# A change to a kernel

A Trainium2 kernel in raw Bass. Each change is traced through the code before it is run; then its result is given, and at the end why.

## The inputs

From the reference program:

~~~python
D_MODEL = 1024
BATCH = 1
SEQ = 256
DEPTH = 2
M_HEADS = 4
M_HEAD_DIM = 128
M_WIDTH = M_HEADS * M_HEAD_DIM
M_CONV = 4
M_CHUNK = 128
M_INIT = -1e30
ROPE_DIM = 64
ROPE_THETA = 10000.0
S_HEADS = 8
S_HEAD_DIM = ROPE_DIM
S_WIDTH = S_HEADS * S_HEAD_DIM
S_KV_RANK = 256
IDX_HEADS = 4
IDX_DIM = ROPE_DIM
IDX_TOPK_MAX = 256
S_QBLOCK = 64
DA_HEADS = 4
DA_HEAD_DIM = ROPE_DIM
DA_V_DIM = 2 * DA_HEAD_DIM
DA_WIDTH = DA_HEADS * DA_V_DIM
DA_QBLOCK = 128
N_BRANCH = 3
BRANCH_WIDTH = 512
FF_DIM = ((8 * D_MODEL + 3 * 256 - 1) // (3 * 256)) * 256
EPS = 1e-6
_SEG_SIZES = (
    2 * M_WIDTH,
    M_WIDTH,
    M_WIDTH,
    2 * M_HEADS,
    S_WIDTH,
    S_KV_RANK,
    IDX_HEADS * IDX_DIM,
    IDX_DIM,
    IDX_HEADS,
    2 * DA_HEADS * DA_HEAD_DIM,
    2 * DA_HEADS * DA_HEAD_DIM,
    DA_WIDTH,
    N_BRANCH * D_MODEL,
)
IN_COLS = sum(_SEG_SIZES)
RET_HEADS = 4
RET_QK_DIM = D_MODEL // RET_HEADS
RET_V_DIM = 2 * RET_QK_DIM
RET_V_TOTAL = RET_HEADS * RET_V_DIM
def setup_inputs(seed=0):
    out = dict(first_inputs(seed))
    for name, value in second_inputs(seed + 1).items():
        if name != "x":
            out[name + "_2"] = value
    return out
def setup_inputs(seed=0):
    import zlib
    import numpy as np
    out = dict(_drawn_inputs(seed))
    spreads = {}
    factors = {'b_gate': 2.691,
     'dsa_kv_norm_g': 3.349,
     'dsa_q_norm_g': 3.19,
     'dsa_k_norm_g': 8.0,
     'norm_ffn0_2': 3.4,
     'norm_final_2': 22.844,
     'norm_mix0_2': 4.488,
     'norm_mix1_2': 8.0,
     'norm_ffn1_2': 64.0}
    for name, (base, spread) in spreads.items():
        noise = np.random.default_rng([zlib.crc32(name.encode()), seed]).standard_normal(out[name].shape)
        drawn = base * np.exp(spread * noise) if base else spread * noise
        out[name] = __import__('jax').numpy.asarray(drawn.astype(out[name].dtype))
    for name, factor in factors.items():
        out[name] = (out[name] * factor).astype(out[name].dtype)
    return out
~~~

## The kernel

This version passes the check below. Parts that the changes do not touch are left out, as marked.

~~~python
import math
from contextlib import ExitStack
import numpy as np
import concourse.bass as bass
from concourse import mybir
F32 = mybir.dt.float32
F32R = mybir.dt.float32r
I32 = mybir.dt.int32
ALU = mybir.AluOpType
ACT = mybir.ActivationFunctionType
AX = mybir.AxisListType
P = 128
# ... lines 13 to 16 left out
DEPTH = 2
HALF = 512
# ... lines 19 to 54 left out
G_MIX, G_FFN, G_CB, G_CW, G_MN, G_KV, G_DO = 0, 16, 32, 48, 112, 120, 124
# ... lines 56 to 60 left out
        self.name, self.sem = name, sem
# ... lines 62 to 67 left out
        self.eng, self.name = eng, name
        self.points, self.at_point = points, {}
    def next(self, sig, n=1):
        sig.seen[self.name] = sig.seen.get(self.name, 0) + n
        return sig.seen[self.name]
    def latest(self, sig):
        return sig.marked
    def point(self, name, sig):
        i = self.at_point[name, sig.name] = self.at_point.get((name, sig.name), -1) + 1
        return self.points[name][i][sig.name]
def build(nc, a, out):
    ctx = ExitStack()
    with ctx:
# ... lines 81 to 86 left out
        qk_gain = sb("qk_gain", [P, 4, DEPTH, HD])
        gateb = sb("gateb", [M_HEADS, DEPTH * 2])
        bgate = sb("bgate", [DEPTH * 6, HALF])
# ... lines 90 to 109 left out
        lam = sb("lam", [P, 4, 2 * DEPTH])
        dgain = sb("dgain", [P, DEPTH])
# ... lines 112 to 126 left out
        with ExitStack() as mixers:
# ... lines 128 to 138 left out
            lamv = pbuf[:, 1, :].rearrange("p (l a d) -> p l a d", l=DEPTH, a=4)
# ... lines 140 to 156 left out
        oT_low = overlay("oT_low", 56 * K, [P, 2 * KT, SEQ], F32R)
# ... lines 158 to 184 left out
        dve_freed = signal("dve_emptied")
        high_made = signal("weights_high")
# ... lines 187 to 189 left out
        low_made = signal("weights_low")
# ... lines 191 to 214 left out
        mrg_dve = signal("merged")
# ... lines 216 to 247 left out
        def group_units(i, groups):
            up = (2 if groups[i][1] == HALF else 1) if i < len(groups) else 0
            return up, groups[i - 1][1] // 256 if i else 0
# ... lines 251 to 254 left out
        groups1 = [(512 * i, 512) for i in range(5)] + [(2560, 256)]
        groups2 = [(512 * i, 512) for i in range(7)]
        block = ctx.enter_context(nc.Block())
        @block.tensor
        def _(eng):
# ... lines 260 to 308 left out
            def hand(ins, b, who):
# ... lines 310 to 312 left out
                last[b] = [(act_freed if who == "act" else dve_freed, sig.marked)]
# ... lines 314 to 317 left out
            def point(name):
                points.setdefault(name, []).append(
                    {act_freed.name: for_act.marked, dve_freed.name: for_dve.marked})
# ... lines 321 to 380 left out
            def chunk_split(who):
                b = [fill(ALL) for _ in range(TT)]
# ... lines 383 to 392 left out
            def to_x_split(lhs, ntile, ready):
                bs = [fill(ALL) for _ in range(4)]
                for k in range(ntile):
                    ready(k)
                    w = take_half(k % 2, False)
                    for tt in range(TT):
                        for h in range(2):
                            ins = mm3(bank[bs[2 * tt + h]][:, :], lambda i: lhs(i, k, tt),
                                      lambda i: w[i][:, h * HALF:(h + 1) * HALF], k == 0, k == ntile - 1)
                            if k == ntile - 1:
                                hand(ins, bs[2 * tt + h], "dve")
                    if k < ntile - 1:
                        half_done(ins)
                    else:
                        half_done(sig=for_dve)
                point("x")
                point("mixed")
            def xnT_wait():
                point("xnT")
                eng.wait_ge(act_freed.sem, pe.point("xnT", act_freed))
                eng.wait_ge(dve_freed.sem, pe.point("xnT", dve_freed))
            def token_major(w_views, n, lhs, ntile, who, pool=ALL, bias=None):
                for tt in range(TT):
                    b = fill(pool)
                    if bias is not None:
                        mm(bank[b][:, 0:n], ident[0:12, bias:bias + 1].broadcast_to([12, P]), bgate[:, 0:n],
                           True, False)
                    for k in range(ntile):
                        w = w_views[k // 4] if ntile == 8 else w_views[k // 2]
                        ins = mm(bank[b][:, 0:n], lhs(k, tt), w[:, k % 4 if ntile == 8 else k % 2, :],
                                 k == 0 and bias is None, k == ntile - 1)
                    hand(ins, b, who(tt))
                return ins
            def xn_tile(k, tt):
                return xnT[:, k, tt * P:(tt + 1) * P]
            def chunk(n, who, bias=None):
                views = [take((4, n)), take((4, n))]
                token_major(views, n, xn_tile, KT, lambda tt: who, bias=bias)
                read_by(for_act, 2)
            def feature_major(who, tiles=4):
                views = [take((4, 512)), take((4, 512))]
                for fp in range(2):
                    b = fill(ALL)
                    for f in range(2):
                        for k in range(KT):
                            c = (2 * fp + f) * P
                            ins = mm(bank[b][:, f * SEQ:(f + 1) * SEQ], views[k // 4][:, k % 4, c:c + P],
                                     xnT[:, k, :], k == 0, k == KT - 1)
                    hand(ins, b, who)
                read_by(for_act if who == "act" else for_dve, 2)
            def to_x(lhs, ntile, units):
                bs = [fill(ALL) for _ in range(4)]
                for u in range(units):
                    w = take((2, 1024))
                    for k in (2 * u, 2 * u + 1):
                        for tt in range(TT):
                            for h in range(2):
                                ins = mm(bank[bs[2 * tt + h]][:, :], lhs(k, tt), w[:, k % 2, h * HALF:(h + 1) * HALF],
                                         k == 0, k == ntile - 1)
                                if k == ntile - 1:
                                    hand(ins, bs[2 * tt + h], "dve")
                    if u < units - 1:
                        read(ins, 1)
                    else:
                        read_by(for_dve, 1)
                point("x")
                point("mixed")
            def tiles(body, big):
                if big is None:
                    body(1)
                else:
                    with eng.If(big):
                        body(1)
                return body(0)
            def gate_or_up(n, who, big=None):
                b = [fill(LOW), fill(LOW)]
                shape = (4, 512) if n == 512 else (8, 256)
                for first in range(0, KT, shape[0]):
                    w = take_split(shape)
                    def body(tt):
                        c = slice(tt * P, (tt + 1) * P)
                        return [mm3(bank[b[tt]][:, 0:n], lambda i: parts[:, i, k, c],
                                    lambda i: w[i][:, k - first, :], k == 0, k == KT - 1)
                                for k in range(first, first + shape[0])]
                    ins = tiles(body, big)
                    if first + shape[0] < KT:
                        ins[-1].then_inc(used.sem, used.tick())
                        split_done(used, 1)
                hand(ins[0], b[1], who)
                hand(ins[-1], b[0], who)
                split_done(for_act if who == "act" else for_dve, 1)
                point("gate" if who == "act" else "up")
            def turn_hidden(n, split_next, big=None):
                eng.wait_ge(dve_freed.sem, pe.point("up", dve_freed))
                b = [fill(LOW), fill(LOW)]
                def body(tt):
                    return [nc.tensor.transpose(bank[b[tt]][:, f * P:(f + 1) * P],
                                                hb[:, tt, f * P:(f + 1) * P], ident) for f in range(n // P)]
                ins = tiles(body, big)
                hand(ins[0], b[1], "act" if split_next else "dve")
                hand(ins[-1], b[0], "act")
                point("turned" if split_next else "turned whole")
                if split_next:
                    for tt in (1, 0):
                        last[b[tt]].append((hidden_low, hidden_low.marked + hidden_low.tick()))
                        low_banks.append(b[tt])
            def down_split(n, first, ends, big=None):
                eng.wait_ge(hidden_low.sem, hidden_at[0])
                for u in range(n // 256):
                    w = take_split((2, 1024))
                    def body(tt):
                        c = slice(tt * P, (tt + 1) * P)
                        return [mm3(bank[4 + 2 * tt + h][:, :], lambda i: parts[:, i, KT + f, c],
                                    lambda i: w[i][:, f % 2, h * HALF:(h + 1) * HALF],
                                    first and f == 0, ends and f == n // P - 1)
                                for f in (2 * u, 2 * u + 1) for h in range(2)]
                    ins = tiles(body, big)
                    if not ends or u < n // 256 - 1:
                        ins[-1].then_inc(used.sem, used.tick())
                        split_done(used, 1)
                if ends:
                    who = "dve" if big is None else "act"
                    for i, b, w in ((0, 6, "dve"), (1, 7, "dve"), (2, 4, who), (3, 5, who)):
                        hand(ins[i], b, w)
                    split_done(for_dve if big is None else for_act, 1)
            def down_whole(n, first, big):
                eng.wait_ge(act_freed.sem, pe.point("turned whole", act_freed))
                eng.wait_ge(dve_freed.sem, pe.point("turned whole", dve_freed))
                for u in range(n // 256):
                    w = take((2, 1024))
                    def body(tt):
                        return [mm(bank[4 + 2 * tt + h][:, :], hT[:, tt, f, :],
                                   w[:, f % 2, h * HALF:(h + 1) * HALF], first and f == 0, False)
                                for f in (2 * u, 2 * u + 1) for h in range(2)]
                    read(tiles(body, big)[-1], 1)
            def ffn(groups):
                for b in (4, 5, 6, 7):
                    free_bank(b)
                for i, (_, n) in enumerate(groups):
                    if i:
                        turn_hidden(groups[i - 1][1], True)
# ... lines 534 to 536 left out
                    if i:
                        down_split(groups[i - 1][1], i == 1, False)
                turn_hidden(groups[-1][1], True)
                hidden_at[0] = hidden_low.marked
                down_split(groups[-1][1], False, True)
# ... lines 542 to 548 left out
            def layer(li):
                norm_transposes()
                xnT_wait()
                for _ in range(2):
# ... lines 553 to 568 left out
                eng.wait_ge(dve_freed.sem, pe.point("ckvT", dve_freed))
# ... lines 570 to 645 left out
                for j in range(6):
                    tt, _, hs = score_bank(j)
# ... lines 648 to 661 left out
                eng.wait_ge(dve_freed.sem, pe.point("dsa", dve_freed))
# ... lines 663 to 689 left out
                eng.wait_ge(mrg_dve.sem, pe.next(mrg_dve))
# ... lines 691 to 696 left out
                ffn(groups1)
# ... lines 698 to 720 left out
            def mlstm_values():
                eng.wait_ge(act_freed.sem, pe.point("v", act_freed))
                for h in range(4):
                    eng.wait_ge(dve_freed.sem, pe.point("weights", dve_freed))
# ... lines 725 to 729 left out
            for li in range(DEPTH):
# ... lines 731 to 733 left out
            for _ in range(8):
# ... lines 735 to 745 left out
            for _ in range(3):
# ... lines 747 to 751 left out
            for h in range(RH):
                eng.wait_ge(dve_freed.sem, pe.point("ret_w", dve_freed))
# ... lines 754 to 779 left out
            ffn(groups2)
            new_stage()
            input_split()
            for part, who in (("C", "act"), ("h", "dve"), ("B", "dve")):
                for _ in range(4):
# ... lines 785 to 808 left out
            eng.wait_ge(dve_freed.sem, pe.point("slots", dve_freed))
            def tokens(e):
                return eng.value_load(cnt[0:1, e:e + 1], min_val=0, max_val=SEQ)
            def gather(big):
                eng.wait_ge(pick_dve.sem, pe.next(pick_dve))
                for pair in ((0, 1), (2, 3)):
                    bs = [fill(LOW) for _ in pair]
# ... lines 816 to 838 left out
            def combine(big):
                eng.wait_ge(act_freed.sem, pe.point("y", act_freed))
                eng.wait_ge(dve_freed.sem, pe.point("y", dve_freed))
                eng.wait_ge(dve_freed.sem, pe.point("put", dve_freed))
# ... lines 843 to 885 left out
        def _(eng):
# ... lines 887 to 910 left out
            def norm_root():
                if points_x[0]:
                    eng.wait_ge(dve_freed.sem, act.point("x", dve_freed))
# ... lines 914 to 927 left out
            def half_highs(count):
                for _ in range(count):
# ... lines 930 to 940 left out
            def norm(gain, evacuate=None):
                norm_root()
                eng.wait_ge(rstd_dve.sem, act.next(rstd_dve))
                A(xs[:, 1, :], x[:, 1, :], ACT.Copy, scale=xsum[:, 3, 1:2]).then_inc(xs_act.sem, xs_act.tick())
                if evacuate is None:
                    evac_features(gain, xnT, (0, 2))
                else:
                    evacuate(gain)
            nth_split = [len(unit_of_split) - EXPERT_SPLIT]
            def expert_high(units):
                for _ in range(units):
# ... lines 952 to 967 left out
            def ffn_act(groups):
                for i in range(len(groups) + 1):
                    if i:
                        hidden_high(groups[i - 1][1])
                    if i < len(groups):
                        gated(groups[i][1])
# ... lines 974 to 992 left out
            def layer(li):
                norm(G_MIX + 8 * li)
# ... lines 995 to 1050 left out
                eng.wait_ge(dve_freed.sem, act.point("floor", dve_freed))
                A(floor[:, 1, :], floor[:, 0, :], ACT.Exp).then_inc(floor_act.sem, floor_act.tick())
                for h in range(M_HEADS):
                    eng.wait_ge(dve_freed.sem, act.point("exponents", dve_freed))
# ... lines 1055 to 1071 left out
                norm(G_FFN + 8 * li, highs)
                ffn_act(groups1)
# ... lines 1074 to 1077 left out
            for li in range(DEPTH):
                layer(li)
            half_highs(2)
            norm(G_MIX0, input_highs)
# ... lines 1082 to 1088 left out
            def o_highs():
                for _ in range(2):
# ... lines 1091 to 1113 left out
            norm(G_FFN0, highs)
            ffn_act(groups2)
            half_highs(2)
            norm(G_MIX1, input_highs)
# ... lines 1118 to 1121 left out
            for c in range(4):
                half_highs(2)
                eng.wait_ge(dve_freed.sem, act.point("conv2 B", dve_freed))
# ... lines 1125 to 1127 left out
            norm(G_FFN1)
# ... lines 1129 to 1136 left out
        def _(eng):
# ... lines 1138 to 1148 left out
            def emptied(ins):
                ins.then_inc(dve_freed.sem, dve_freed.tick())
                eng.wait_ge(dve_freed.sem, dve.latest(dve_freed))
# ... lines 1152 to 1164 left out
            def evac_features(gain):
                for kp in (1, 3):
# ... lines 1167 to 1174 left out
                    ins.then_inc(dve_freed.sem, dve_freed.tick())
            def norm(gain, evacuate=None):
                norm_inverse()
                V.tensor_scalar(xs[:, 0, :], x[:, 0, :], xsum[:, 3, 0:1], None,
                                ALU.mult).then_inc(xs_dve.sem, xs_dve.tick())
                (evacuate or evac_features)(gain)
            def first_lows(gain):
                weights_low(1)
                lows(gain)
            def lows(gain, dst=parts):
                for kp in range(4):
                    eng.wait_ge(act_freed.sem, dve.point("input", act_freed))
                    b = bank[low_banks[nth_low[0]]]
                    nth_low[0] += 1
                    for j in range(2):
                        k = 2 * kp + j
                        ins = V.scalar_tensor_tensor(dst[:, 1, k, :], b[:, j * SEQ:(j + 1) * SEQ],
                                                     gcol[:, gain + k:gain + k + 1], dst[:, 0, k, :].bitcast(F32),
                                                     ALU.mult, ALU.subtract)
                    ins.then_inc(x_low.sem, 1)
            def weights_low(units):
                for _ in range(units):
                    n, m = unit_of_split[nth_split[0]], nth_split[0]
                    nth_split[0] += 1
                    if m < dense_splits:
                        eng.wait_ge(high_made.sem, m + 1)
                    else:
                        eng.wait_ge(high_act.sem, m - dense_splits + 1)
                    V.tensor_tensor(split[:, m % SPLITS, 1, :], ring[:, n % RING, :],
                                    split[:, m % SPLITS, 0, :].bitcast(F32),
                                    ALU.subtract).then_inc(low_made.sem, low_made.tick())
            nth_half = [0]
            def half_lows(count):
                for _ in range(count):
                    h = nth_half[0]
                    nth_half[0] += 1
                    n, j, by_column = unit_of_half[h]
                    high, low = place_half(h, by_column)
                    eng.wait_ge(half_high.sem, h + 1)
                    V.tensor_tensor(low, half_of(n, j, by_column), high.bitcast(F32),
                                    ALU.subtract).then_inc(half_low.sem, half_low.tick())
            def input_lows(gain):
                half_lows(2)
                lows(gain, xparts)
                half_lows(2)
            def add_to_x(tiles=(0, 1)):
                for tt in tiles:
                    for h in range(2):
                        b = take()
                        o = x[:, tt, h * HALF:(h + 1) * HALF]
                        ins = V.tensor_tensor(o, b[:, :], o, ALU.add)
                        ins.then_inc(dve_freed.sem, dve_freed.tick())
                eng.wait_ge(dve_freed.sem, dve.latest(dve_freed))
            def hidden_product(n):
                eng.wait_ge(act_freed.sem, dve.point("gate", act_freed))
                for tt in (1, 0):
                    b = take()
                    ins = V.tensor_tensor(hb[:, tt, 0:n], b[:, 0:n], sg[:, tt, 0:n], ALU.mult)
                    ins.then_inc(dve_freed.sem, dve_freed.tick())
            def hidden_lows(n):
                eng.wait_ge(act_freed.sem, dve.point("turned", act_freed))
                for tt in (1, 0):
                    b = bank[low_banks[nth_low[0]]]
                    nth_low[0] += 1
                    f = slice(KT, KT + n // P)
                    c = slice(tt * P, (tt + 1) * P)
# ... lines 1241 to 1256 stand in the diff
                for e in range(NE):
                    for i in range(GROUPS):
                        if i and i - 1 in DOWN_SPLIT:
                            weights_low(2)
                        weights_low(1)
                        hidden_product(HALF)
                        if i == 0 and e:
                            add_to_x()
                        weights_low(1)
                        if i + 1 < GROUPS or e + 1 < NE:
                            weights_low(1)
                        if i in DOWN_SPLIT:
                            hidden_lows(HALF)
                        else:
                            b = take()
                            V.tensor_copy(hT[:, 1, :, :].rearrange("p f t -> p (f t)"),
                                          b[:, :]).then_inc(dve_freed.sem, dve_freed.tick())
                        if i == 0:
                            b = take()
                            V.tensor_copy(putT.rearrange("p s t -> p (s t)"),
                                          b[:, :]).then_inc(dve_freed.sem, dve_freed.tick())
                            if e + 1 < NE:
                                picks(e + 1)
                        if i + 1 < GROUPS:
                            weights_low(1)
                    if e + 1 < NE:
                        lows(G_FFN1)
                        weights_low(3)
                    for h in range(2):
                        b = take()
                        V.tensor_copy(ysb[:, 1, h * HALF:(h + 1) * HALF], b[:, :]).then_inc(dve_freed.sem, dve_freed.tick())
                add_to_x()
            def heads_sum(src, n_heads, width, o):
                sq = tmp[:, 0, 0:n_heads * width].rearrange("p (h d) -> p h d", h=n_heads)
                then(V.tensor_tensor(sq, src, src, ALU.mult))
                then(V.tensor_reduce(o, sq, AX.X, ALU.add))
            def heads(ap, h):
                return ap.rearrange("p (h d) -> p h d", h=h)
            def rope(src, nh, tt, inverse, gain, dst=None, done=None):
                a = heads(tmp[:, 0, 0:nh * HD], nh)
                t = heads(tmp[:, 1, 0:nh * HD], nh)
                v = heads(src, nh)
                if inverse is not None:
                    then(V.tensor_tensor(a, v, bc(inverse, HD), ALU.mult))
                    then(V.tensor_tensor(a, a, gain.unsqueeze(1).broadcast_to([P, nh, HD]), ALU.mult))
                    v = a
                c2 = const[:, K_C2 + tt * HD:K_C2 + (tt + 1) * HD].unsqueeze(1).broadcast_to([P, nh, HD])
                s2 = const[:, K_S2 + tt * HD:K_S2 + (tt + 1) * HD].unsqueeze(1).broadcast_to([P, nh, HD])
                H = HD // 2
                V.tensor_tensor(t[:, :, 0:H], v[:, :, H:HD], s2[:, :, 0:H], ALU.mult)
                then(V.tensor_tensor(t[:, :, H:HD], v[:, :, 0:H], s2[:, :, H:HD], ALU.mult))
                then(V.tensor_tensor(a, v, c2, ALU.mult))
                ins = V.tensor_tensor(heads(src, nh) if dst is None else dst, a, t, ALU.add)
                sig = done or dve_step
                ins.then_inc(sig.sem, sig.tick())
                eng.wait_ge(sig.sem, dve.latest(sig))
            eng.wait_ge(params.sem, dve.next(params, 16 * PARAMS))
            b = take()
            emptied(V.tensor_copy(gcol[:, :], b[:, 0:G_ROWS]))
            for li in range(DEPTH):
                lam_init = 0.8 - 0.6 * math.exp(-0.3 * li)
                ins = V.tensor_scalar(dgain[:, li:li + 1], gcol[:, G_DO + li:G_DO + li + 1], 1.0 - lam_init, None,
# ... lines 1319 to 1322 left out
            prod = tmp[:, 0, 0:2 * DEPTH * HD].rearrange("p (n d) -> p n d", d=HD)
# ... lines 1324 to 1327 left out
            for li in range(DEPTH):
# ... lines 1329 to 1374 left out
            def mlstm_weights():
                b = take()
                V.tensor_copy(floor[:, 0, :], b[:, 0:8]).then_inc(dve_freed.sem, dve_freed.tick())
                for h in range(M_HEADS):
                    b = take()
                    ins = V.tensor_tensor(pbuf[:, h, 0:384], b[:, 0:384], const[:, K_CMT:K_CMT + 384], ALU.add)
                    ins.then_inc(dve_freed.sem, dve_freed.tick())
# ... lines 1382 to 1385 left out
                    ins.then_inc(dve_freed.sem, dve_freed.tick())
# ... lines 1387 to 1448 left out
            def layer(li):
                norm(G_MIX + 8 * li)
# ... lines 1451 to 1481 left out
                ins.then_inc(dve_freed.sem, dve_freed.tick())
# ... lines 1483 to 1500 left out
                then(inverse_root(hsum, slice(kB, kY)))
                for tt in range(TT):
                    rope(kv[:, tt, 0:HALF], 8, tt, hsum[:, 3, kB + 8 * tt:kB + 8 * tt + 8], qk_gain[:, 1, li, :],
                         done=rope_dve if tt else None)
                top_keys()
                scores(lambda tt: msel[:, 0:P] if tt == 0 else msel[:, P:384])
                mlstm_scans()
                eng.wait_ge(act_freed.sem, dve.point("dq", act_freed))
                z_sums(((1, (C_DQ, 8, HD)),))
                eng.wait_ge(act_freed.sem, dve.point("dk", act_freed))
                z_sums(((2, (C_DK, 8, HD)),))
                mean_squares(z_heads(1, 8, 24), z_heads(0, 8, 24), HD)
                z_inverse(8, 24)
                rope_from_z(C_DQ, 1)
                rope_from_z(C_DK, 2)
                eng.wait_ge(prob_act.sem, 12 * li + 6)
                then(V.reciprocal(psum_row[:, 1, :], psum_row[:, 0, :]))
                for tt in range(TT):
                    b = take()
                    ins = V.tensor_tensor(heads(yb[:, tt, :], 8), heads(b[:, :], 8), bc(psum_row[:, 1, 8 * tt:8 * tt + 8], HD),
                                          ALU.mult)
                    ins.then_inc(dve_freed.sem, dve_freed.tick())
                def merge(br, first):
                    eng.wait_ge(act_freed.sem, dve.point("gates", act_freed))
                    for tt in range(TT):
                        for h in range(2):
                            b = take()
                            g = zc(tt, C_G + br * D + h * HALF, HALF)
                            m = xs[:, tt, h * HALF:(h + 1) * HALF]
                            if first:
                                emptied(V.tensor_tensor(m, b[:, :], g, ALU.mult))
                            else:
                                t = tmp[:, 2 * (tt % 2) + h, :]
                                emptied(V.tensor_tensor(t, b[:, :], g, ALU.mult))
                                ins = V.tensor_tensor(m, m, t, ALU.add)
                                if br == 0:
                                    then(ins)
                    return ins if not first else None
                mlstm_weights()
                merge(1, True)
                mlstm_values()
                scores(lambda tt: const[:, K_DIAG:K_DIAG + P] if tt == 0 else causal2)
                eng.wait_ge(prob_act.sem, 12 * li + 12)
                then(V.reciprocal(psum_row[:, 1, :], psum_row[:, 0, :]))
                then(V.tensor_scalar(psum_row[:, 2, :], psum_row[:, 1, :], lam[:, 3, li:li + 1], None, ALU.mult))
                for n in range(8):
                    tt, h = n // 4, n % 4
                    ns = SEQ if tt else P
                    j = 2 * (1 + h // 2) if tt else 0
                    cols = slice((h % 2) * ns, (h % 2 + 1) * ns) if tt else slice(h * ns, (h + 1) * ns)
                    c = 8 * tt + 2 * h
                    t = tmp[:, n % 2, 0:ns]
                    then(V.tensor_scalar(t, pbuf[:, j + 1, cols], psum_row[:, 2, c + 1:c + 2], None, ALU.mult))
                    p = pbuf[:, j, cols]
                    ins = V.scalar_tensor_tensor(p, p, psum_row[:, 1, c:c + 1], t, ALU.mult, ALU.add)
                    if n in (3, 5, 7):
                        ins.then_inc(diff_dve.sem, diff_dve.tick())
                for tt in range(TT):
                    b = take()
                    V.tensor_copy(yb[:, tt, :], b[:, :]).then_inc(dve_freed.sem, dve_freed.tick())
                eng.wait_ge(dve_freed.sem, dve.latest(dve_freed))
                out_norm().then_inc(yb_dve.sem, yb_dve.tick())
                merge(0, False)
# ... lines 1564 to 1572 stand in the diff
            then(V.tensor_copy(cz[:, P:SEQ], const[:, K_DIAG:K_DIAG + P]))
            for li in range(DEPTH):
                layer(li)
            norm(G_MIX0, input_lows)
            eng.wait_ge(late.sem, dve.next(late, 32))
            for i in range(8):
                half_lows(1)
                b = take()
                t1, t2 = b[:, 0:SEQ], b[:, SEQ:HALF]
                c, s = table2[:, K_COSR:K_COSR + SEQ], table2[:, K_SINR:K_SINR + SEQ]
                u = [tmp[:, j, 0:SEQ] for j in range(4)]
                V.tensor_tensor(u[0], t1, c, ALU.mult)
                V.tensor_tensor(u[1], t2, s, ALU.mult)
                V.tensor_tensor(u[2], t1, s, ALU.mult)
                emptied(V.tensor_tensor(u[3], t2, c, ALU.mult))
                o = (rq, rk)[i // RH]
                f = 2 * (i % RH)
                V.tensor_tensor(o[:, f, :], u[0], u[1], ALU.subtract)
                V.tensor_tensor(o[:, f + 1, :], u[2], u[3], ALU.add).then_inc(ret_dve.sem, ret_dve.tick())
                eng.wait_ge(ret_dve.sem, dve.latest(ret_dve))
                half_lows(1)
            half_lows(4)
            for h in range(RH):
                b = take()
                d = table2[:, K_DECAY + h * 384:K_DECAY + (h + 1) * 384]
                ins = V.tensor_tensor(rw[:, h, :], b[:, 0:384], d, ALU.mult)
                ins.then_inc(dve_freed.sem, dve_freed.tick())
            half_lows(16)
            eng.wait_ge(act_freed.sem, dve.point("ret_o", act_freed))
            mean_squares(hsum[:, 1, 0:8], hsum[:, 0, 0:8], HALF)
            then(inverse_root(hsum, slice(0, 8)))
            def gate_o(h):
                eng.wait_ge(act_freed.sem, dve.point("ret_g", act_freed))
                for tt in range(TT):
                    o = rv[:, tt, h * HALF:(h + 1) * HALF]
                    ins = V.scalar_tensor_tensor(o, o, hsum[:, 3, 2 * h + tt:2 * h + tt + 1],
                                                 rg[:, h, tt, :], ALU.mult, ALU.mult)
                ins.then_inc(rets_dve.sem, rets_dve.tick())
            def o_lows(h):
                for fp in (2 * h, 2 * h + 1):
                    eng.wait_ge(act_freed.sem, dve.point("input", act_freed))
                    b = bank[low_banks[nth_low[0]]]
                    nth_low[0] += 1
                    f = slice(2 * fp, 2 * fp + 2)
                    V.tensor_tensor(oT_low[:, f, :].rearrange("p f t -> p (f t)"), b[:, :],
                                    oT_high[:, f, :].rearrange("p f t -> p (f t)").bitcast(F32),
                                    ALU.subtract).then_inc(x_low.sem, 1)
            for h in range(1, RH):
                gate_o(h - 1)
                half_lows(4)
                o_lows(h - 1)
            gate_o(RH - 1)
            half_lows(4)
            o_lows(RH - 1)
            half_lows(8)
            add_to_x()
            norm(G_FFN0, first_lows)
            ffn_dve(groups2)
            add_to_x((1, 0))
            norm(G_MIX1, input_lows)
            half_lows(8)
            for c in range(4):
                half_lows(1)
# ... lines 1636 to 1647 left out
            for c in range(4):
                pair = slice(2 * c, 2 * c + 2)
                b = take()
                V.tensor_tensor(cC[:, pair, :], b[:, :].rearrange("p (f t) -> p f t", f=2), cC[:, pair, :],
                                ALU.mult).then_inc(dve_freed.sem, dve_freed.tick())
                eng.wait_ge(dve_freed.sem, dve.latest(dve_freed))
# ... lines 1654 to 1659 left out
            norm(G_FFN1)
# ... lines 1661 to 1665 left out
                l = rt[:, R_LOGIT, tt, :]
                other = l.unsqueeze(1).broadcast_to([P, NE, NE])
                mine = bc(l, NE)
                c0, c1 = (cmp[:, i, :].rearrange("p (a b) -> p a b", a=NE) for i in range(2))
                V.tensor_tensor(c0, other, mine, ALU.is_gt)
                then(V.tensor_tensor(c1, other, mine, ALU.is_equal))
                then(V.tensor_tensor(c1, c1, tri, ALU.mult))
                then(V.tensor_tensor(c0, c0, c1, ALU.add))
                then(V.tensor_reduce(rt[:, R_RANK, tt, :], c0, AX.X, ALU.add))
            V.tensor_scalar(r[R_M0], r[R_RANK], 0.0, None, ALU.is_equal)
            V.tensor_scalar(r[R_M1], r[R_RANK], 1.0, None, ALU.is_equal)
            V.tensor_scalar(r[R_MASK], r[R_RANK], 2.0, None, ALU.is_lt).then_inc(mask_dve.sem, mask_dve.tick())
            eng.wait_ge(mask_dve.sem, dve.latest(mask_dve))
            for i, m in enumerate((R_M0, R_M1)):
                then(V.tensor_tensor(r[R_TMP], r[m], r[R_LOGIT], ALU.mult))
                then(V.tensor_reduce(rt2[:, i, :], r[R_TMP], AX.X, ALU.add))
            V.tensor_tensor(rt2[:, 2, :], rt2[:, 1, :], rt2[:, 0, :], ALU.subtract).then_inc(diff2_dve.sem, diff2_dve.tick())
            eng.wait_ge(exp2_act.sem, dve.next(exp2_act))
            then(V.tensor_scalar(rt2[:, 4, :], rt2[:, 3, :], 1.0, None, ALU.add))
            then(V.reciprocal(rt2[:, 4, :], rt2[:, 4, :]))
            then(V.tensor_tensor(rt2[:, 5, :], rt2[:, 3, :], rt2[:, 4, :], ALU.mult))
            then(V.tensor_tensor(r[R_GATE], r[R_M0], bc(rt2[:, 4, :], NE), ALU.mult))
            then(V.tensor_tensor(r[R_TMP], r[R_M1], bc(rt2[:, 5, :], NE), ALU.mult))
            then(V.tensor_tensor(r[R_GATE], r[R_GATE], r[R_TMP], ALU.add))
            then(V.tensor_scalar(r[R_TMP], r[R_MASK], -1000.0, 1000.0, ALU.mult, ALU.add))
            b = take()
            V.memset(route[:, :, :, NE:NE + 1], 0.0)
            V.memset(cnt[:, NE:NE + 1], 0)
            V.tensor_copy(cnt[:, 0:NE], b[:, 16:24])
            V.tensor_copy(route[:, 1, :, 0:NE], r[R_GATE])
            emptied(V.tensor_tensor(route[:, 0, :, 0:NE], b[:, 0:16].rearrange("p (t e) -> p t e", t=TT), r[R_TMP],
                                    ALU.add))
            iota = const[:, K_IOTA:K_IOTA + SEQ]
            def picks(e):
                for tt in range(TT):
                    s, g = (route[:, i, tt, e:e + 1] for i in range(2))
                    V.tensor_scalar(pick[:, tt, :], iota, s, None, ALU.is_equal)
                    ins = V.tensor_scalar(pickg[:, tt, :], iota, s, g, ALU.is_equal, ALU.mult)
                ins.then_inc(pick_dve.sem, pick_dve.tick())
            picks(0)
            weights_low(1)
            lows(G_FFN1)
            weights_low(3)
            experts_dve()
            norm_inverse()
            for tt in range(TT):
                ins = V.scalar_tensor_tensor(xs[:, tt, :], x[:, tt, :], xsum[:, 3, tt:tt + 1], fin_g[:, :], ALU.mult, ALU.mult)
            ins.then_inc(out_dve.sem, out_dve.tick())
        @block.gpsimd
        def _(eng):
            pool = Engine(eng, "pool", points)
            nth_split = [0]
            def weights_high(groups):
                first = nth_split[0]
                for i in range(len(groups) + 1):
                    up, dn = group_units(i, groups)
                    for _ in range(2 * up + dn):
                        n, m = unit_of_split[nth_split[0]], nth_split[0]
                        nth_split[0] += 1
                        arrived = loaded[n % RING]
                        eng.wait_ge(arrived.sem, 16 * (n // RING + 1))
                        if m - SPLITS >= first:
                            sig, value = split_read[m - SPLITS]
# ... lines 1729 to 1737 stand in the diff
            n = 0
            def rows(name, lo, count, cols=P):
                return a[name][lo:lo + count, :]
            def load(dst, src):
                eng.dma_start(dst, src).then_inc(params.sem, params.tick(16))
            for name, r0, nr, t in (("norm_mix_g", G_MIX, 16, 0), ("norm_ffn_g", G_FFN, 16, 0),
                                    ("mlstm_conv_b", G_CB, 16, 0), ("mlstm_conv_w", G_CW, 64, 0),
                                    ("mlstm_norm_g", G_MN, 8, 0), ("dsa_kv_norm_g", G_KV, 4, 0),
                                    ("diff_out_norm_g", G_DO, 2, 0), ("norm_mix0_2", G_MIX0, 8, 1),
                                    ("norm_ffn0_2", G_FFN0, 8, 1), ("norm_mix1_2", G_MIX1, 8, 1),
                                    ("norm_ffn1_2", G_FFN1, 8, 1), ("conv_w_2", G_CW2, 24, 1)):
                r = r0 - (G_ROWS_A if t else 0)
                load(grow[r:r + nr, t, :], a[name + "_rows"])
            load(const[:, :], a["tables"])
            load(x[:, :, :], a["x"].rearrange("b (t p) c -> p (b t) c", p=P))
            for i, name in enumerate(("dsa_q_norm_g", "dsa_k_norm_g", "diff_q_norm_g", "diff_k_norm_g")):
                load(qk_gain[:, i, :, :], a[name].partition_broadcast(P))
            load(lamv[:, :, :, :], a["diff_lambda"].partition_broadcast(P))
            load(gateb[:, :], a["gate_b_by_head"])
            load(bgate[:, :], a["b_gate"].rearrange("l (c n) -> (l c) n", n=HALF))
            load(w_rt[:, :, :], a["moe_router_2"].rearrange("(k p) c -> p k c", p=P))
            assert params.marked == 16 * PARAMS
            def stream(src, shape):
                nonlocal n
                if n >= RING:
                    sig, value = unit_read[n - RING]
                    eng.wait_ge(sig.sem, value)
                eng.dma_start(place(n, shape), src).then_inc(loaded[n % RING].sem, 16)
                n += 1
            def columns(w, col, width=512):
                for kh in range(2):
                    stream(unit_k(w, col, width, kh), (4, width))
            def pairs_of(w, col, count):
                for i in range(count):
                    stream(w[:, col + 256 * i:col + 256 * (i + 1)].rearrange("(k p) c -> p k c", p=P), (8, 256))
            def rows_of(w, count, first=0):
                for r in range(first, first + count):
                    stream(unit_r(w, r), (2, 1024))
            def ffn_stream(groups, wg, wu, wd):
                def part(w, c, width):
                    if width == 512:
                        columns(w, c)
                    else:
                        stream(w[:, c:c + width].rearrange("(k p) c -> p k c", p=P), (8, width))
                for i in range(len(groups) + 1):
                    if i < len(groups):
                        c, width = groups[i]
                        part(wg, c, width)
                        part(wu, c, width)
                    if i:
                        c, width = groups[i - 1]
                        rows_of(wd, width // 256, c // 256)
            for li in range(DEPTH):
                w_in = a["w_in"][li]
                def gates(branch):
                    for i in range(2):
                        columns(w_in, C_G + (2 * branch + i) * HALF)
                def branch(br):
                    rows_of(a["w_branch"][li, br], 2)
                columns(w_in, C_QK)
                columns(w_in, C_QK + 512)
                for col, width in (z_ckv, z_index, z_if_sq):
                    columns(w_in, col, width)
# ... lines 1801 to 1811 left out
                ffn_stream(groups1, wgu[:, 0:FF1], wgu[:, FF1:2 * FF1], a["w_down"][li])
            eng.wait_ge(mrg_dve.sem, DEPTH)
# ... lines 1814 to 1819 left out
            ffn_stream(groups2, a["ffn_w_gate_2"], a["ffn_w_up_2"], a["ffn_w_down_2"])
# ... lines 1821 to 1823 left out
            for e in range(NE):
                ffn_stream(groups2, a["moe_w_gate_2"][e], a["moe_w_up_2"][e], a["moe_w_down_2"][e])
# ... lines 1826 to 1866 left out
def kernel(**inputs):
# ... lines 1868 to 1872 left out
    gate_b = np.asarray(inputs["mlstm_gate_b"]).reshape(2 * DEPTH, M_HEADS)
# ... lines 1874 to 1881 left out
~~~

## The check

Each version is built for the chip and then run in the instruction-level simulator with its race detector on. The run must end, and the outputs must be finite and agree with the reference within bounds. A version can fail by a data race, a semaphore race, a deadlock, NaN or inf, wrong values, a read of memory that it has not written, or a refusal by the build. The simulator fills memory that was never written with NaN and refuses most reads of bytes that still belong to an earlier tile.

## Change 1, to the kernel above

~~~diff
--- before.py
+++ after.py
@@ -1241,16 +1241,16 @@
                     V.tensor_tensor(parts[:, 1, f, c], b[:, 0:n].rearrange("p (f t) -> p f t", t=P),
                                     parts[:, 0, f, c].bitcast(F32),
                                     ALU.subtract).then_inc(hidden_low.sem, 1)
-            def ffn_dve(groups):
+            def ffn_dve(groups, ready=1):
                 for i in range(len(groups) + 1):
                     up, dn = group_units(i, groups)
-                    weights_low((up or dn) - (1 if i < 2 else 0))
-                    if i:
+                    if i == 0:
+                        weights_low(2 * up + 1 - ready)
+                    else:
+                        weights_low((up or dn) - (1 if i < 2 else 0))
                         hidden_lows(groups[i - 1][1])
-                    if up:
-                        weights_low(up + dn)
-                    if i == 0:
-                        weights_low(1)
+                        if up:
+                            weights_low(up + dn)
                     if i < len(groups):
                         hidden_product(groups[i][1])
             def experts_dve():
@@ -1564,9 +1564,10 @@
                 ins = merge(2, False)
                 ins.then_inc(mrg_dve.sem, mrg_dve.tick())
                 evac_features(None)
+                weights_low(4)
                 add_to_x()
-                norm(G_FFN + 8 * li, first_lows)
-                ffn_dve(groups1)
+                norm(G_FFN + 8 * li, lows)
+                ffn_dve(groups1, 4)
                 add_to_x((1, 0))
             causal2 = cz[:, :]
             V.memset(cz[:, 0:P], 0.0)
@@ -1729,9 +1730,11 @@
                             eng.wait_ge(sig.sem, value)
                         nc.gpsimd.tensor_scalar(split[:, m % SPLITS, 0, :], ring[:, n % RING, :], 1.0, 0.0, ALU.mult,
                                                 ALU.add).then_inc(high_made.sem, high_made.tick())
-            for groups in (groups1, groups1, groups2):
-                eng.wait_ge(dve_freed.sem, pool.point("mixed", dve_freed))
-                weights_high(groups)
+            for _ in range(DEPTH):
+                eng.wait_ge(mrg_dve.sem, pool.next(mrg_dve))
+                weights_high(groups1)
+            eng.wait_ge(dve_freed.sem, pool.point("mixed", dve_freed))
+            weights_high(groups2)
         @block.sync
         def _(eng):
             sp = Engine(eng, "sp", points)
~~~

### Trace

1. The diff, hunk by hunk.
   - `ffn_dve` gains `ready=1` and regroups its `weights_low` calls. It touches `split` slots and the semaphores `high_made` and `low_made`.
   - DVE `layer`: `weights_low(4)` now precedes `add_to_x()`, `norm` takes `lows` in place of `first_lows`, and `ffn_dve(groups1, 4)` is called.
   - GpSimd: three waits on `pool.point("mixed", dve_freed)` become two waits on `mrg_dve` and then a single wait on `pool.point("mixed", dve_freed)` before `weights_high(groups2)`.

2. Count of low halves for `groups1` (five of 512, one of 256). `group_units` gives (up, dn) = (2,0), (2,2), (2,2), (2,2), (2,2), (1,2), (0,1). GpSimd makes the sum of `2 * up + dn`, which is 4+6+6+6+6+4+1 = 33.
   - Old DVE: 1 in `first_lows`; then 1+2+1 = 4 at i=0; 1+4 at i=1; 2+4 at each of i=2..4; 1+3 at i=5; 1 at i=6. The total is 33.
   - New DVE: 4 before `add_to_x`; then `2 * up + 1 - ready` = 4+1-4 = 1 at i=0; the rest is as before. The total is 33 again, and five are done before the first `hidden_product` in both versions.

3. `ffn_dve(groups2)` keeps `first_lows`, which makes one. With `ready=1`, i=0 makes 4+1-1 = 4, matching the old 1+2+1. For i≥1 the else branch has the old statements in the old order, `if up:` included. At the last i, up=0 and dn=2, so `weights_low(2)` precedes `hidden_lows`. This regrouping does not alter the schedule of `groups2`.

4. Can `weights_low(4)` before `add_to_x()` deadlock through GpSimd? It waits `high_made.sem >= m + 1` for m = 0..3 in layer 0. Had GpSimd kept waiting for "mixed", that value would come from `for_dve.marked` at the end of `to_x`, which needs `add_to_x` itself, and a cycle would result. The new `eng.wait_ge(mrg_dve.sem, pool.next(mrg_dve))` asks for 1, then 2, and `ins.then_inc(mrg_dve.sem, mrg_dve.tick())` stands before `weights_low(4)` on DVE. That edge is acyclic.

5. Can the ring starve those four? The last unit of `to_x` is freed by `read_by(for_dve, 1)`, hence by the last matmul of `to_x`. With F the first FFN unit, unit F+3 waits for unit F+3-RING, and that is F-1 or later only if RING ≤ 4. RING's value is left out, so no failure follows.

6. Can the split slots starve them? `if m - SPLITS >= first` imposes a wait on m = first+3 only if SPLITS ≤ 3; then PE would have to read split 0, which needs the new x. SPLITS is also left out. In the printed FFN schedule m=9 is made before `hidden_product(1)`, and at SPLITS=2 it would wait for `split_read[7]`, the last up unit. SPLITS stays open, and 4 in `ready` suggests four slots.

7. Is it safe to write `split` after `mrg_dve` rather than after "mixed" in the layers? `merge(2, False)` is the last mixer arithmetic on DVE, and the increment rides its final instruction. The Trainium skill's rule is that an increment on the producing engine instruction fires on its completion. `to_x` reads `w = take((2, 1024))`, a ring unit, not `split`. In layer 1, slots left by layer 0's FFN were read long before that merge. Where `split` lies relative to the mixer buffers is left out; nothing printed shows a conflict.

8. Now the last GpSimd wait. Which value does the single `pool.point("mixed", dve_freed)` return? `point` does `i = self.at_point[name, sig.name] = self.at_point.get((name, sig.name), -1) + 1` and then `return self.points[name][i][sig.name]`. The index counts this engine's own calls.
   - Old: the three calls returned entries 0, 1 and 2.
   - New: the first and only call returns entry 0.

9. Which event is entry 0? `to_x` and `to_x_split` each end with `point("mixed")`, and `setdefault(name, []).append(...)` stores them in PE program order. The old code used entry 0 for layer 0, entry 1 for layer 1 and entry 2 for the retention output before `groups2`. The layer's call of `to_x` is in left-out lines, but the old three-way loop only makes sense with that order. The new wait before `weights_high(groups2)` therefore asks for layer 0's `dve_freed` value. By then GpSimd has passed `mrg_dve` at 2, which DVE reaches after layer 0's `add_to_x`. The wait is already met and orders nothing.

10. Does another line hold `weights_high(groups2)` back? Two remain.
   - `if m - SPLITS >= first` exempts the first SPLITS units, since `first` is reset to 66 on entry to this call.
   - `eng.wait_ge(arrived.sem, 16 * (n // RING + 1))` waits only for the ring load. SP issues that once `unit_read[n - RING]` is met, which concerns the unit RING places earlier, a unit of the retention stage. It does not mean that stage's final matmuls have ended.

   GpSimd can therefore write `split[:, 66 % SPLITS, 0, :]` and its successors during the retention output projection, one mix early.

11. What uses those bytes then? In that stage PE takes weight halves by `take_half(k % 2, False)`, and DVE writes them by `place_half(h, by_column)`. The last is freed only by `half_done(sig=for_dve)`, and old entry 2 waited for the `dve_freed` count that follows it. The placement of these halves and of `oT_low = overlay("oT_low", 56 * K, ...)` is left out. The old wait is what kept FFN slots apart from that stage. If the stage's halves or overlays share `split`'s bytes, GpSimd's `tensor_scalar` writes meet PE reads and DVE/ACT writes with nothing between them. Per the Trainium skill, engines are independent processors ordered only by semaphores, so queue order gives no cover.

12. Could this instead be a hang or a semaphore race? The early writes still tick `high_made` in order, and DVE's `m + 1` waits are on one monotone producer. The fault is an ordering loss on memory. Wrong values could follow, but the unordered access is met first.

13. Weighing: the counts balance, and the early `weights_low(4)` is acyclic given enough slots. The lost index is firm: `weights_high(groups2)` now waits for layer 0's mix instead of retention's. The remaining doubt is whether the stage's buffers share memory with `split`, which is not printed; the purpose of the old third wait points that way. The forecast is a data race on the split storage in the retention stage.

Verdict before the run: it fails with a data race (chance of passing: 14 in 100).

### Result

The version failed with a data race.

~~~text
RaceCondition: Single-core race (core 0)
WRITE(split) without proper synchronization with prior op READ(oT_low) which is PE instruction #3948, but this WRITE is only synchronized with PE instructions through #3942.
Prior Instruction I-4757 :  PE Matmult out=[dt.float32@bank0_set:[[512, 128], [1, 512]]] in=[dt.float32r@halves_set+4608:[[8192, 128], [1, 512]], dt.float32r@oT_low_set+512:[[4096, 128], [1, 128]]] start_tensor_calc=False stop_tensor_calc=False tile_size=(128, 128) tile_position=(0, 0) 
Current Instruction I-25297 :  PL TensorScalarPtr wait:S[weights_loaded4]>=496 out=[dt.float32r@split_set+8192:[[16384, 128], [1, 2048]]] in=[dt.float32@ring_set+8192:[[12288, 128], [1, 2048]], 1, 0] op0=AluOpType.mult reverse0=False op1=AluOpType.add reverse1=False apply_transpose=False is_tensor_scalar_addr=False is_scalar_tensor_tensor=False is_tensor_tensor_scan=False negate_second_output=False  update:S[weights_high]++1
~~~

## Trying a fix

Steps 8 to 10 found it. The message's row sizes give SPLITS 4 and RING 6; `split_set+8192` is slot 2, which is m = 66, the first unit of `weights_high(groups2)`, written over `oT_low` still read by PE #3948. Entry 2 of "mixed" must be awaited.

~~~diff
--- before.py
+++ after.py
@@ -1734,5 +1734,6 @@
                 eng.wait_ge(mrg_dve.sem, pool.next(mrg_dve))
                 weights_high(groups1)
-            eng.wait_ge(dve_freed.sem, pool.point("mixed", dve_freed))
+            for _ in range(DEPTH + 1):
+                eng.wait_ge(dve_freed.sem, pool.point("mixed", dve_freed))
             weights_high(groups2)
         @block.sync
~~~

Three calls return entries 0, 1 and 2; the first two are already met, and the third restores the old wait before m = 66. No cycle arises, since `first_lows` stands after the retention `add_to_x()`. The layers keep their early start on `mrg_dve`, and four slots suffice for `weights_low(4)`. The remaining risk is a later fault hidden by this one; the layer writes precede m = 66 on GpSimd and raised nothing. Chance of passing: 92 in 100.

The patched version passed the check.

The pass confirms that entry 2 closes the race; the patched version was not run on a chip. It cures the fault, since GpSimd again waits for the retention output before `weights_high(groups2)`. The waits on entries 0 and 1 only advance the index and are already met there, so both layers keep the early start. The index could instead be advanced by an unwaited `pool.point("mixed", dve_freed)` inside the `DEPTH` loop.

## Why change 1 failed

`Engine.point` counts only the caller's own earlier calls, `self.at_point.get((name, sig.name), -1) + 1`, while `points[name]` grows each time PE runs `point("mixed")`. Before the change GpSimd made three calls, and the third kept `weights_high(groups2)` behind the retention output. A chip could compute wrong values: the engines are independent processors ordered only by semaphores, so bytes of `oT_low` may be overwritten before PE reads them (not run).

The trace in hindsight. The forecast was right, by the right cause. Steps 8 and 9 decided it. Recounted, 33 units per layer, `first` at 66 and the step 6 count that at SPLITS=2 m = 9 would wait for `split_read[7]` hold.

Steps 5, 6, 7 and 11 rested on left-out sizes or placement, and step 9 on an unprinted call of `to_x`. The message's row sizes close steps 5 and 6, and its overlap of `split` with `oT_low` closes the doubt in step 11. The pass of the patched version bears out step 9's order of entries and shows no fault in the early layer writes of step 7.

To carry over. When a change adds or removes an engine's calls for a named point that is indexed by call count, recount which recorded entry each later call returns. An entry recorded before the one that is needed still takes a call, waited on or not; entries after the last one needed take none.
